# A change to a kernel

A Trainium2 kernel in Tile. Each change is traced through the code before it is run; then its result is given, and at the end why.

## The inputs

From the reference program:

~~~python
D_MODEL = 1024
BATCH = 1
SEQ = 1024
DEPTH = 2
DEC_BATCH = 1
DEC_SEQ = 32
PAST_LEN = 512
CHUNK = 64
Q_BLOCK = 128
MLA_HEADS = 4
MLA_NOPE = 64
MLA_ROPE = 32
MLA_V = 64
MLA_Q_LORA = 384
MLA_KV_LORA = 256
ROPE_THETA = 10000.0
GDN_HEADS = 4
GDN_DK = 128
GDN_DV = 128
CONV_W = 4
FOX_HEADS = 4
FOX_HD = 64
FOX_BIAS_INIT = 3.0
N_MEM = 256
MEM_HEADS = 4
MEM_HD = 128
D_FF = 4 * D_MODEL
ALPHA = (2 * DEPTH) ** 0.25
BETA = (8 * DEPTH) ** -0.25
LN_EPS = 1e-5
RMS_EPS = 1e-6
GDN_QK = GDN_HEADS * GDN_DK
GDN_V = GDN_HEADS * GDN_DV
GDN_CONV_DIM = 2 * GDN_QK + GDN_V
FOX_W = FOX_HEADS * FOX_HD
MLA_W = MLA_HEADS * MLA_V
MIX_WIDTH = MLA_W + GDN_V + FOX_W
MEM_W = MEM_HEADS * MEM_HD
IN_SPLITS = (MLA_Q_LORA, MLA_KV_LORA + MLA_ROPE, GDN_QK, GDN_QK, GDN_V, GDN_V, GDN_HEADS, GDN_HEADS,
             FOX_W, FOX_W, FOX_W, FOX_HEADS)
IN_DIM = sum(IN_SPLITS)
kernel_name = 'hybrid_streaming_encoder_step'
~~~

The reference program's inputs, by name, type and shape:

~~~text
x_prompt: float32 [1, 1024, 1024]
x_sample: float32 [1, 32, 1024]
cache_mla_ckv: float32 [2, 1, 512, 256]
cache_mla_kpe: float32 [2, 1, 512, 32]
cache_fox_k: float32 [2, 1, 512, 4, 64]
cache_fox_v: float32 [2, 1, 512, 4, 64]
cache_fox_logf: float32 [2, 1, 512, 4]
state_gdn: float32 [2, 1, 4, 128, 128]
state_gdn_conv: float32 [2, 1, 3, 1536]
cache_mem_k: float32 [2, 1, 256, 4, 128]
cache_mem_v: float32 [2, 1, 256, 4, 128]
mem_prompt: float32 [1, 256, 1024]
ln_in_g: float32 [1024]
ln_in_b: float32 [1024]
w_in: float32 [2, 1024, 3500]
qa_g: float32 [2, 384]
kva_g: float32 [2, 256]
w_uq: float32 [2, 384, 384]
w_ukv: float32 [2, 256, 512]
gdn_conv_w: float32 [2, 4, 1536]
gdn_a_log: float32 [2, 4]
gdn_dt_bias: float32 [2, 4]
gdn_norm_g: float32 [2, 128]
fox_bf: float32 [2, 4]
w_out: float32 [2, 1024, 1024]
w_xq: float32 [2, 1024, 512]
w_mk: float32 [2, 1024, 512]
w_mv: float32 [2, 1024, 512]
w_xo: float32 [2, 512, 1024]
w_ff1: float32 [2, 1024, 4096]
w_ff2: float32 [2, 4096, 1024]
ln_g: float32 [2, 3, 1024]
ln_b: float32 [2, 3, 1024]
~~~

## The kernel

This version passes the check below. Parts that the changes do not touch are left out, as marked.

~~~python
import math
from contextlib import ExitStack
import numpy as np
import concourse.bass as bass
import concourse.tile as tile
from concourse import mybir
F32 = mybir.dt.float32
F32R = mybir.dt.float32r
BF16 = mybir.dt.bfloat16
AF = mybir.ActivationFunctionType
ALU = mybir.AluOpType
AX = mybir.AxisListType
D = 1024
SEQ = 1024
NS = 32
T = SEQ + NS
PAST = 512
DEPTH = 2
NCH = 3
CW = T // NCH
CHUNKS = [(i * CW, CW) for i in range(NCH)]
ROW = 1062
H = 4
# ... lines 24 to 38 stand in the diff
        self.sb = ctx.enter_context(tc.tile_pool(name="sb", bufs=1))
        self.pp = ctx.enter_context(tc.tile_pool(name="pp", bufs=1, space=bass.MemoryType.PSUM))
# ... lines 41 to 47 stand in the diff
    def nm(self, s):
        self.n += 1
        return f"{s}_{self.n}"
    def tl(self, tag, shape, dt=F32, name="t", bufs=None):
        return self.sb.tile(list(shape), dt, tag=tag, bufs=bufs or self.BUFS[tag], name=self.nm(name))
    def col(self, name, n, bufs=1):
# ... lines 54 to 59 stand in the diff
        return self.dp.tile(shape, dt, name=self.nm(name), tag=name, bufs=2)
    def split(self, hi, lo, src, eng=None):
        self.nc.scalar.copy(hi, src)
        (eng or self.nc.vector).tensor_sub(lo, src, hi.bitcast(F32))
    def mm3(self, ps, lhs, rhs, first, last):
        mm = self.nc.tensor.matmul
        mm(ps, lhs[0], rhs[0], start=first, stop=False)
        mm(ps, lhs[0], rhs[1], start=False, stop=False)
        return mm(ps, lhs[1], rhs[0], start=False, stop=last)
    def unit(self, src, cols=1024, tags="ww"):
        lo, hi = (self.tl(t, [128, 1024], F32R, name="wu", bufs=8 if t == "w" else None) for t in tags)
        for c in range(0, cols, 512):
            raw = self.tl("ws", [128, 512], name="ws")
            self.nc.sync.dma_start(raw, src[:, c:c + 512])
            self.split(hi[:, c:c + 512], lo[:, c:c + 512], raw)
        return hi, lo
    def k3(self, u, nk):
        return [a.rearrange("p (k m) -> p k m", k=nk) for a in u]
    def rsqrt(self, out, x, eps, scale=1.0):
        self.nc.scalar.activation(out, x, AF.Ln, bias=eps, scale=scale)
        self.nc.scalar.activation(out, out, AF.Exp, scale=-0.5)
# ... lines 81 to 84 left out
        nc, I = self.nc, self.I
# ... lines 86 to 111 left out
    def layer_norm(self, Y, g, b, X, c, dst, pe="", n=4):
# ... lines 113 to 129 left out
        some = [(k // 4, slice(k % 4, k % 4 + n)) for k in range(0, 8, n)]
        wide = lambda x: x[:, None, :].to_broadcast([128, n, CW])
        for j, (i, kn) in enumerate(some):
            nc.vector.tensor_sub(Y[i][:, kn, cs], Y[i][:, kn, cs], wide(pm[:, :CW]))
            for k in range(n * j, n * j + n):
# ... lines 135 to 138 left out
                elif k:
# ... lines 140 to 145 left out
        for j, (i, kn) in enumerate(some):
            Yk = Y[i][:, kn, cs]
            nc.vector.tensor_mul(Yk, Yk, wide(rs))
            for k in range(n * j, n * j + n):
                if X is None and c == NCH - 1 and k % 2:
                    nc.vector.tensor_scalar(y(k), y(k), g[:, k:k + 1], b[:, k:k + 1], ALU.mult, ALU.add)
                else:
                    nc.scalar.activation(y(k), y(k), AF.Identity, bias=b[:, k:k + 1], scale=g[:, k:k + 1])
            if X is not None:
                hi, lo = (x[i][:, kn, cs] for x in X)
                self.split(hi, lo, Yk)
# ... lines 157 to 159 left out
    def new_x(self):
        return [[self.tl("u", [128, 4, ROW], F32R, name="X") for _ in range(2)] for _ in range(2)]
    def new_y(self, src, fill=True):
        Y = [self.tl("u", [128, 4, ROW], name="Y") for _ in range(2)]
        if fill:
            for c in range(NCH):
                self.fill_y(Y, src, c)
        return Y
    def fill_y(self, Y, src, c):
        cs = slice(c * CW, (c + 1) * CW)
        for i in range(2):
# ... lines 171 to 177 stand in the diff
            evict(c, ps[:, :CW])
    def xr(self, X):
        return lambda k, c: [x[k // 4][:, k % 4, c * CW:(c + 1) * CW] for x in X]
    def silu(self, y, n):
        nc = self.nc
        t = self.tl("x", [128, ROW], name="sg")[:, :n]
        nc.scalar.activation(t, y, AF.Exp, scale=-1.0)
        nc.scalar.activation(t, t, AF.Ln, bias=1.0)
        nc.scalar.activation(t, t, AF.Exp, scale=-1.0)
        nc.vector.tensor_mul(y, y, t)
    def gates(self, l, misc):
# ... lines 189 to 191 left out
        for t in range(NT + 1):
            n = 128 if t < NT else NS
            nc.tensor.transpose(pt[:n, 32 * t:32 * t + 32], misc[64:96, 128 * t:128 * t + n], self.ident[64:96, 64:96])
        tmp = self.tl("r", [128, 7, 108], name="gt")
# ... lines 196 to 200 left out
        nc.vector.tensor_copy(x3[:, 0:NT], pt3[:, 0:NT, 0:12])
        nc.vector.tensor_copy(x3[:NS, NT:], pt3[:NS, NT:, 0:12])
        b12 = self.prm[:, l * P_LAYER + P_B12:l * P_LAYER + P_B12 + 12]
        nc.vector.tensor_add(x3, x3, b12[:, None, :].to_broadcast([128, 9, 12]))
        nc.vector.scalar_tensor_tensor(ab, x, -1.0, x, ALU.mult, ALU.max)
        nc.scalar.activation(e, ab, AF.Exp, scale=-1.0)
# ... lines 207 to 217 left out
        nc.scalar.activation(b3, m3[:, :, 4:8], AF.Exp)
# ... lines 219 to 221 left out
        nc.gpsimd.dma_start(self.O["logf"][l, 0:SEQ].rearrange("(t p) h -> p t h", p=128), f3[:, 0:NT])
        nc.gpsimd.dma_start(self.O["logf"][l, SEQ:T], f3[:NS, NT])
        ea = S("ea", 4)
        nc.scalar.activation(ea, self.prm[:, l * P_LAYER + P_AL:l * P_LAYER + P_AL + 4], AF.Exp)
# ... lines 226 to 229 left out
        nc.vector.scalar_tensor_tensor(g3, g3, -1.0, ea[:, None, :].to_broadcast([128, 9, 4]), ALU.mult, ALU.mult)
# ... lines 231 to 242 left out
        nc.scalar.activation(eG, G, AF.Exp)
        nc.scalar.activation(eGL, GL, AF.Exp)
        nc.vector.tensor_sub(dk, GL, G)
        nc.scalar.activation(dk, dk, AF.Exp)
# ... lines 247 to 249 left out
        nc.scalar.copy(gr[:36], pr[:36, :128])
# ... lines 251 to 253 left out
    def gdn_proj(self, l, h, X, more=(), park=False):
        nc, I, O = self.nc, self.I, self.O
# ... lines 256 to 262 left out
        def conv(j):
            ct = 4 * j + h
            xp = xps[j]
            nc.gpsimd.dma_start(O["conv"][l, 0, ct], xp[:, 1024:1027])
            nc.gpsimd.dma_start(O["conv"][l, 1, ct], xp[:, 1059:1062])
            y = row(j)[:, :1059]
            cw = lambda i: self.par(l, P_CW, 4 * ct + i)
            nc.scalar.activation(y, xp[:, 0:1059], AF.Copy, scale=cw(0))
            for i in range(1, 4):
                nc.vector.scalar_tensor_tensor(y, xp[:, i:i + 1059], cw(i), y, ALU.mult, ALU.add)
# ... lines 273 to 275 left out
        def evict(j):
            def fn(c, ps):
# ... lines 278 to 280 left out
                nc.scalar.copy(xp[:, 3 + c0:3 + c0 + n], ps[:, :n])
# ... lines 282 to 284 left out
                if n < CW:
                    nc.scalar.copy(xp[:, 1030:1062], ps[:, n:])
            return fn
        if more:
            jobs = list(more)
            for j in range(3):
                xps.append(self.tl("xr"[j % 2], [128, ROW], name="xp"))
                jobs.append((self.k3(self.unit(I["w_in"][l, 4 * h + j]), 8), evict(j)))
            for c in range(NCH):
                for W, ev in jobs:
                    self.proj(W, self.xr(X), 8, ev, [c])
            for j in range(3):
                conv(j)
        else:
            for j in range(3):
                xps.append(self.tl("x", [128, ROW], name="xp"))
# ... lines 301 to 303 left out
        W = self.k3(self.unit(I["w_in"][l, 4 * h + 3]), 8)
        z = row(3)
        self.proj(W, self.xr(X), 8, lambda c, ps: nc.scalar.copy(z[:, c * CW:(c + 1) * CW], ps))
# ... lines 307 to 313 left out
        for j, n in enumerate((1059, 1059, 1059, T)):
# ... lines 315 to 331 left out
        ps = self.ps("s")
# ... lines 333 to 355 left out
        ps = lambda: self.ps("s")[:p, :32 * nt].rearrange("p (t n) -> p t n", t=nt)
# ... lines 357 to 360 left out
        py = ps()
# ... lines 362 to 364 left out
    def gdn_tri(self, h, gt, q, k):
        nc = self.nc
        Gb = self.tl("r", [128, NT, 128], name="Gb")
# ... lines 368 to 382 left out
    def gdn_inverse(self, Nt, beta):
# ... lines 384 to 386 left out
        W, pr, L = v(inv[:, 0:128], 8), v(inv[:, 128:256], 8), v(inv[:, 256:512], 16)
        R, TTw, T64 = v(inv[:, 0:256]), v(inv[:, 256:512]), v(inv[:, 512:1024])
        T, Z = T64[:, :, 0:32], T64[:, :, 32:64]
        TT, D, B = Nt, T, pr
# ... lines 391 to 417 left out
        py = self.level(Z, T, TTw, R, 4, NT)
# ... lines 419 to 460 left out
    def gdn_step(self, S, kT, qT, TT, Pt, kd, vs, eG, eGL, nb2, o, n, first=False):
# ... lines 462 to 488 left out
    def gdn_out(self, l, h, o, rq, z):
# ... lines 490 to 492 left out
        for t in range(NT):
            nc.scalar.activation(scr, o[:, t], AF.Square, scale=rq[:, t:t + 1], accum_out=ss[:, t:t + 1])
        f = self.col("of", 8, 2)
        self.rsqrt(f, ss, self.eps6, scale=1.0 / 128)
        nc.vector.tensor_mul(f, f, rq[:, :NT])
        for t in range(NT):
            nc.vector.tensor_scalar_mul(o[:, t], o[:, t], f[:, t:t + 1])
        for t in range(0, NT, 4):
# ... lines 501 to 503 left out
            for a in range(0, 512, 256):
                c0 = 128 * t + a
                b, raw = self.mix_tile("gq", 256)
                nc.vector.scalar_tensor_tensor(raw, pt[:, a:a + 256], self.par(l, P_GNG), z[:, c0:c0 + 256], ALU.mult, ALU.mult)
# ... lines 508 to 516 left out
    def gdn_head(self, l, h, gt, y):
        nc, O = self.nc, self.O
        q, k, v, z = (y[:, j] for j in range(4))
        if h < 2:
            for j, (a, c) in enumerate(((q, 1027), (k, 1027), (v, 1027), (z, SEQ))):
                nc.scalar.copy(self.samp[:, h, j], a[:, c:c + NS])
        Nt, Pt = self.gdn_tri(h, gt, q, k)
        TT, irk, nb2 = self.gdn_inverse(Nt, gt["beta"][:, :NT, h])
        cols = [128 * t for t in range(NT)]
        with self.tc.issue_after(self.last_inv):
            kd = self.token_major(self.tl("k", [128, NT, 128], name="kd"), k, cols, 128, gt["dk"][:, :, h])
            vs = self.token_major(v[:, :SEQ].rearrange("p (t n) -> p t n", t=NT), v, cols, 128, irk)
# ... lines 529 to 531 left out
        for t in range(NT):
            cs = slice(128 * t, 128 * t + 128)
            S = self.gdn_step(S, k[:, cs], q[:, cs], TT[:, t], Pt[:, t], kd[:, t], vs[:, t],
                              gt["eG"][:, t, h:h + 1], gt["eGL"][:, t, h:h + 1], nb2[:, t:t + 1], o[:, t], 128, first=t == 0)
        nc.gpsimd.dma_start(O["gdn"][l, 0, h], S)
        self.gdn_out(l, h, o, rq, z)
    def gdn_sample(self, l, gt):
        nc, I, O = self.nc, self.I, self.O
# ... lines 540 to 542 left out
        pss = self.ps("s")
        for j in range(2):
            for h in range(H):
                nc.tensor.matmul(pss[:n, 4 * j + h:4 * j + h + 1], sq[:, h, j], self.ones[:, 0:1], start=True, stop=True)
        ss = self.col("sssq", 8)
        nc.vector.memset(ss, 1.0)
        nc.vector.tensor_copy(ss[:n], pss[:n, 0:8])
        self.irk, self.nb2 = self.gdn_norms(ss[:, 4:8], gt["beta"][:, 8])
# ... lines 551 to 554 left out
        Gb, Nt, TT, W = (w[:, j] for j in range(4))
        nc.scalar.dma_start(Gb[:n], gt["gd"][None, 32:36, 0:n].to_broadcast([n, H, n]))
        for h in range(H):
            nc.vector.scalar_tensor_tensor(Gb[:n, h], Gb[:n, h], gt["G"][:n, 8, h:h + 1], self.Mg[:n, :n], ALU.subtract, ALU.min)
        nc.scalar.activation(Gb[:n], Gb[:n], AF.Exp)
# ... lines 560 to 564 left out
        for h in range(H):
            nc.vector.scalar_tensor_tensor(Nt[:n, h], pa[:n, h, 0], self.nb2[:n, h:h + 1], Gb[:n, h], ALU.mult, ALU.mult)
        nc.vector.tensor_mul(Gb[:n], pa[:n, :, 1], Gb[:n])
        x = self.tl("r", [128, 3, H, 32], name="sR")
        Z, R, T, TTw = x[:n, 0], x[:n, 1], x[:n, 2], W[:n]
        at = lambda a: a[:n, None, :].to_broadcast([n, H, 32])
# ... lines 571 to 573 left out
        for i in range(1, 5):
            nc.vector.tensor_mul(Z, Nt[:n], at(self.lev[:, i]))
            py = self.level(Z, T, TTw, R, 1, H)
            if i < 4:
                nc.scalar.copy(T, py)
            nc.vector.transpose(TTw if i < 4 else TT[:n], py)
        return TT, Gb
    def gdn_sample_step(self, l, gt, TT, Gb):
        nc, I, O = self.nc, self.I, self.O
# ... lines 583 to 592 left out
        for src, dst, sc in ((k, kd, lambda h: c(gt["dk"], h)), (v, vs, lambda h: self.irk[:n, h:h + 1])):
# ... lines 594 to 596 left out
            for h in hs:
                nc.scalar.activation(dst[:n, h], pt[:n, h], AF.Copy, scale=sc(h))
        yield
# ... lines 600 to 604 left out
        for h in hs:
            nc.vector.scalar_tensor_tensor(rr[:n, h], pk[:n, h], c(gt["eG"], h), vs[:n, h], ALU.mult, ALU.subtract)
            nc.scalar.activation(o[:n, h], pq[:n, h], AF.Copy, scale=c(gt["eG"], h))
        yield
        p2 = v4(self.ps("o"))
        for h in hs:
            nc.tensor.matmul(p2[:n, h], TT[:n, h], rr[:n, h], start=True, stop=True)
        for h in hs:
            nc.vector.tensor_scalar_mul(vr[:n, h], p2[:n, h], self.nb2[:n, h:h + 1])
        yield
# ... lines 615 to 617 left out
        for h in hs:
            nc.tensor.matmul(p4[:n, h], Gb[:n, h], vr[:n, h], start=True, stop=True)
        for h in hs:
            nc.vector.scalar_tensor_tensor(S[:, h], S[:, h], gt["eGL"][:, 8, h:h + 1], p3[:, h], ALU.mult, ALU.add)
        nc.gpsimd.dma_start(O["gdn"][l, 1].rearrange("h k v -> k h v"), S)
        nc.vector.tensor_add(o[:n], p4[:n], o[:n])
        ss, f = self.col("sss", 4), self.col("sof", 4)
        for h in hs:
            nc.scalar.activation(rr[:n, h], o[:n, h], AF.Square, scale=self.rq[:n, h:h + 1], accum_out=ss[:n, h:h + 1])
        self.rsqrt(f[:n], ss[:n], self.eps6[:n], scale=1.0 / 128)
# ... lines 628 to 630 left out
        yield
        pt = self.ps("t")
        for h in hs:
            nc.tensor.transpose(pt[:, n * h:n * h + n], o[:n, h], self.ident[:n, :n])
        b, raw = self.mix_tile("q", H * n)
        s3 = lambda a: a.rearrange("p (h n) -> p h n", h=H)
        nc.vector.scalar_tensor_tensor(s3(raw), s3(pt[:, :H * n]), self.par(l, P_GNG), z, ALU.mult, ALU.mult)
# ... lines 638 to 665 stand in the diff
            self.later(None)
        if n > 1:
            nc.vector.tensor_add(sm[:, 0], sm[:, 0], sm[:, 1])
        r = self.tl("m", [128, 128], name="ri")
        nc.vector.reciprocal(sm[:, 1], sm[:, 0])
        nc.scalar.copy(r.rearrange("p (h d) -> p h d", h=2), sm[:, 1, :, None].to_broadcast([128, 2, 64]))
        self.later(lambda: self.attend_out(Ps, k0 // 128, r, V, tl, c0))
# ... lines 673 to 676 left out
    def attend_out(self, Ps, kts, r, V, tl, c0):
        nc, tc = self.nc, self.tc
        po = self.ps("o")
        with tc.issue_after(self.last_pv[-2]) if len(self.last_pv) > 1 else ExitStack():
            for k0 in range(0, kts, 2):
                ks = range(k0, min(k0 + 2, kts))
                pt = self.ps("s")
                PT = self.tl("x", [128, 2, 2, 128], name="PT")
                for k in ks:
                    for h in range(2):
                        c = 256 * (k - k0) + 128 * h
                        nc.tensor.transpose(pt[:, c:c + 128], Ps[h][:, 128 * k:128 * k + 128], self.ident)
                m = len(ks)
                nc.scalar.copy(PT[:, :m].rearrange("p i h n -> p (i h n)"), pt[:, :256 * m])
                for k in ks:
                    for h in range(2):
                        nc.tensor.matmul(po[64 * h:64 * h + 64, 0:128], V[k][:, 64 * h:64 * h + 64], PT[:, k - k0, h],
                                         start=k == 0, stop=k == kts - 1)
            mm = nc.tensor.transpose(po[:, 128:256], r, self.ident)
        self.last_pv.append(mm.ins)
        self.nmx += 1
        b, raw = self.mix_tile(("q", "ln", "q", "ln", "q")[self.nmx % 5], 128)
        nc.scalar.copy(raw, po[:, 0:128])
# ... lines 700 to 702 left out
        self.nc.tensor.matmul(ps, self.idb, m, start=False, stop=True)
    def attend_sample(self, kk, q, kn, K, Vn, Vp, mask, scale, tl0):
# ... lines 705 to 711 left out
        P = self.tl("k", [128, ROW], name="sP")
        if mask is not None:
            nc.vector.tensor_add(P[:, 0:n], s2[:, 0:n], mask)
            new = P[:, 0:n]
# ... lines 716 to 720 left out
        nc.vector.tensor_scalar(st[:, 3:4], st[:, 0:1], st[:, 1:2], -scale, ALU.max, ALU.mult)
        nc.scalar.activation(P[:, 512:1024], s1, AF.Exp, bias=st[:, 3:4], scale=scale, accum_out=st[:, 4:5])
        nc.scalar.activation(P[:, 0:n], new, AF.Exp, bias=st[:, 3:4], scale=scale, accum_out=st[:, 5:6])
        nc.vector.tensor_add(st[:, 6:7], st[:, 4:5], st[:, 5:6])
        nc.vector.reciprocal(st[:, 7:8], st[:, 6:7])
        nc.vector.tensor_scalar_mul(P[:, 0:n], P[:, 0:n], st[:, 7:8])
        nc.vector.tensor_scalar_mul(P[:, 512:1024], P[:, 512:1024], st[:, 7:8])
        PT = self.wt([128, 5, 128], "sPT")
        def transposed():
            pt = self.ps("s")
            p2 = self.ps("s")
            for t in range(4):
                nc.tensor.transpose(pt[:, 128 * t:128 * t + 128], P[:, 512 + 128 * t:640 + 128 * t], self.ident)
            nc.tensor.transpose(p2[:n, 0:128], P[:, 0:n], self.ident)
            nc.scalar.copy(PT[:, 0:4], pt)
            nc.vector.tensor_copy(PT[:n, 4], p2[:n, 0:128])
        def out():
# ... lines 738 to 746 left out
            nc.scalar.copy(raw.rearrange("p (a n) -> p a n", a=2), po[:, :, 0:n])
# ... lines 748 to 751 left out
    def rms_chunk(self, raw, n, g):
# ... lines 753 to 762 left out
        self.rsqrt(rs, pv[:, :CW], self.eps6, scale=D / (128.0 * n))
        for i in range(n):
            nc.vector.scalar_tensor_tensor(raw[:, i], raw[:, i], g[:, i:i + 1], rs, ALU.mult, ALU.mult)
# ... lines 766 to 771 left out
    def mla_lora(self, l, X):
        I, L0 = self.I, l * P_LAYER
# ... lines 774 to 779 left out
        for i0, n, g, up in ((20, 3, P_QAG, self.up_q), (23, 2, P_KVG, self.up_kv)):
            if n == 3:
                U = [self.raw_unit(I["w_uq"][l, hp], 768) for hp in range(2)]
            else:
                U = self.raw_unit(I["w_ukv"][l])
            W = [self.k3(self.unit(I["w_in"][l, i0 + i]), 8) for i in range(n)]
            for c in range(NCH):
                raw = self.tl("x", [128, 3, CW], name="lora")
                for i in range(n):
                    self.proj(W[i], self.xr(X), 8, lambda c, ps: self.nc.scalar.copy(raw[:, i], ps), [c])
# ... lines 790 to 797 left out
    def up_q(self, l, U, raw, c):
# ... lines 799 to 802 left out
        for h in range(H):
            W = U[h // 2][:, 384 * (h % 2):384 * (h % 2) + 384].rearrange("p (k m) -> p k m", k=3)
            ps = self.ps("w")
            for k in range(3):
                nc.tensor.matmul(ps[:, :CW], W[:, k], raw[:, k], start=k == 0, stop=k == 2)
            b = self.tl("x", [128, 2, CW], F32R, name="qf")
            hi, lo = b[:, 0], b[:, 1]
            u, f = hi.bitcast(F32), lo.bitcast(F32)
            nc.scalar.copy(f[0:64], ps[0:64, :CW])
# ... lines 812 to 816 left out
            self.split(hi[0:96], lo[0:96], f[0:96])
            nc.gpsimd.dma_start(self.mqd[h, :, :, cs], b[0:96].bitcast(F32))
    def up_kv(self, l, U, raw, c):
        nc, O = self.nc, self.O
        c0, n = c * CW, min(CW, SEQ - c * CW)
        nc.gpsimd.dma_start(O["ckv"][l].rearrange("(i p) t -> p i t", p=128)[:, :, c0:c0 + CW], raw[:, :2])
        wk, wv = (U[:, a:a + 512].rearrange("p (k m) -> p k m", k=2) for a in (0, 512))
        for hp in range(2):
            ps = self.ps("w")
            for k in range(2):
                nc.tensor.matmul(ps[:, :CW], wk[:, k, 128 * hp:128 * hp + 128], raw[:, k], start=k == 0, stop=k == 1)
            b = self.tl("x", [128, 2, CW], F32R, name="kb")
            nc.scalar.copy(b[:, 0, :n], ps[:, :n])
            nc.vector.tensor_sub(b[:, 1, :n], ps[:, :n], b[:, 0, :n].bitcast(F32))
            nc.gpsimd.dma_start(self.mkd[hp, :, :, c0:c0 + n], b[:, :, :n].bitcast(F32))
            if n < CW:
                for hh in range(2):
                    nc.scalar.copy(self.mks[0:64, 2 * hp + hh], ps[64 * hh:64 * hh + 64, n:CW])
                    nc.vector.tensor_copy(self.mks[64:96, 2 * hp + hh], self.kpen[64:96])
# ... lines 836 to 842 left out
            self.park_v(self.mvd[c0 + a:c0 + b], ps, m)
    def mla_past(self, l):
        nc, I = self.nc, self.I
        self.mkp = self.dram("mkp", [2, 128, PAST])
        self.mvp = self.dram("mvp", [PAST, 256])
        U = self.raw_unit(I["w_ukv"][l])
        wk, wv = (U[:, a:a + 512].rearrange("p (k m) -> p k m", k=2) for a in (0, 512))
# ... lines 850 to 856 stand in the diff
            nc.scalar.copy(f, ps)
# ... lines 858 to 864 stand in the diff
            nc.scalar.copy(f, ps[:, :256])
            nc.gpsimd.dma_start(self.mvp[128 * t:128 * t + 128], f)
            yield
    def kpe(self, l, misc):
        nc, I, O = self.nc, self.I, self.O
        tab = self.tl("r", [128, ROW], name="tab")
        nc.sync.dma_start(tab[0:64, :T], I["tab"][0:64])
# ... lines 872 to 877 left out
        nc.gpsimd.dma_start(O["kpe"][l], t[64:96, :T])
        self.kped = self.dram("kped", [32, 2, T])
        nc.scalar.copy(s[64:96, :T], t[64:96, :T])
# ... lines 881 to 886 left out
    def park_v(self, dst, ps, n=128):
        f = self.tl("q", [128, 256], name="vb")
        self.nc.scalar.copy(f[:n], ps[:n, :256])
        self.nc.gpsimd.dma_start(dst, f[:n])
        return f
    def load_v(self, src):
        V = [self.wt([128, 4, 256], "V") for _ in range(2)]
        for i, v in enumerate(V):
# ... lines 895 to 900 left out
    def mla_head(self, h):
        A = self.tl("u", [128, 4, ROW], F32R, name="mlaA")
        hr = slice(64 * (h % 2), 64 * (h % 2) + 64)
        self.nc.sync.dma_start(A[0:96, 0:2, :T].bitcast(F32), self.mqd[h])
        self.nc.sync.dma_start(A[0:64, 2:4, :SEQ].bitcast(F32), self.mkd[h // 2, hr])
        self.nc.sync.dma_start(A[64:96, 2:4, :T].bitcast(F32), self.kped)
        return A
    def mla_sample(self, l):
        nc, I = self.nc, self.I
        K = [self.wt([128, 2, 512], "mlaK") for _ in range(2)]
        for hp in range(2):
            nc.sync.dma_start(K[hp][0:64], self.mkp[hp].rearrange("(a p) n -> p a n", a=2))
            for hh in range(2):
                nc.sync.dma_start(K[hp][64:96, hh], I["kpe_past"][l])
        Vp = self.wt([128, 4, H, 64], "mlaVp")
        nc.sync.dma_start(Vp.rearrange("p t h d -> p t (h d)"), self.mvp.rearrange("(t p) d -> p t d", p=128))
        Vn = self.sample_v(self.mvd[SEQ:T], "mlaVn")
        return lambda: self.attend_sample(96, self.mqs, self.mks, lambda h: K[h // 2][0:96, h % 2], Vn, lambda i, h: Vp[:, i, h],
                                          None, 96.0 ** -0.5, 0)
    def mla_attend(self, hp, A, V, b):
        def scores(a, q0, lo, hi):
            w = max(hi - lo, 256)
            def fn(ps):
                diag = hi == q0 + 128
                self.mm3(ps, [a[0:96, i, q0:q0 + 128] for i in range(2)],
                         [a[0:96, 2 + i, lo:lo + w] for i in range(2)], True, not diag)
                if diag:
                    self.mask(ps[:, hi - lo - 128:hi - lo], self.mmla)
            return hi - lo, w, fn
        self.attend_pair(scores, A, V, 96.0 ** -0.5, hp, hp, b)
# ... lines 931 to 937 stand in the diff
        self.foxd = self.dram("foxd", [4, 128, 2, T])
        self.fsd = self.dram("fsd", [4, 128, NS])
        self.fvd = self.dram("fvd", [T, 256])
        for i in range(4):
            W = self.k3(self.unit(I["w_in"][l, 16 + i]), 8)
            def evict(c, ps):
                cs = slice(c * CW, (c + 1) * CW)
                b = self.tl("x", [128, 2, CW], F32R, name="fb")
                nc.scalar.copy(b[:, 0], ps)
                nc.vector.tensor_sub(b[:, 1], ps, b[:, 0].bitcast(F32))
                nc.gpsimd.dma_start(self.foxd[i, :, :, cs], b.bitcast(F32))
                if i < 2 and c < NCH - 1:
                    return
                f = self.tl("q", [128, CW], name="fqk")
                nc.scalar.copy(f, ps)
                if i >= 2:
                    nc.gpsimd.dma_start(O["fk"][l, 128 * (i - 2):128 * (i - 1), cs], f)
                if c == NCH - 1:
                    nc.gpsimd.dma_start(self.fsd[i], f[:, CW - NS:])
            for c in range(NCH):
                self.proj(W, self.xr(X), 8, evict, [c])
                yield
        us = [self.unit(I["w_fv"][l, i]) for i in range(2)]
# ... lines 961 to 967 stand in the diff
            v = self.park_v(self.fvd[c0:c0 + n], ps, n)
            nc.gpsimd.dma_start(O["fv"][l, c0:c0 + n], v[:n])
            yield
    def fox_cum(self, l, gt):
        nc, I = self.nc, self.I
        f3 = gt["logf"]
# ... lines 974 to 999 left out
        for i, sgn in enumerate((1.0, -1.0)):
# ... lines 1001 to 1006 left out
    def fox_head(self, h):
# ... lines 1008 to 1016 left out
        for i in range(2):
            ld(a[64:68, 2 * i + 1, :SEQ].rearrange("r (t n) -> r t n", t=NT),
               self.frsd[8 * h:8 * h + 8, i].rearrange("t r n -> r t n"))
        return a
    def fox_sample(self, l):
        nc, I, f = self.nc, self.I, self.frd
        ld = nc.sync.dma_start
        K = [self.wt([128, 2, 512], "foxK") for _ in range(2)]
        qs, ks = (self.tl("sqk", [128, H, NS], name="fqs") for _ in range(2))
        nc.vector.memset(qs[64:66], 1.0)
        nc.vector.memset(ks[64:66], 1.0)
        for hp in range(2):
            nc.vector.memset(K[hp][64:66], 1.0)
            for hh in range(2):
                h = 2 * hp + hh
                ld(K[hp][0:64, hh], I["fk_past"][l, hp, 64 * hh:64 * hh + 64])
                ld(K[hp][64:65, hh].rearrange("p (t n) -> p t n", n=128), f[None, 32 + 4 * h:36 + 4 * h, 1, 0:128])
        for x, a in enumerate((qs, ks)):
            for h in range(H):
                ld(a[0:64, h], self.fsd[2 * x + h // 2, 64 * (h % 2):64 * (h % 2) + 64])
            ld(a[65 - x:66 - x], f[None, 0:4, x, 128:160])
        Vp = self.wt([128, 4, H, 64], "foxVp")
        ld(Vp.rearrange("p t h d -> p t (h d)"), I["fv_past"][l].rearrange("(t p) d -> p t d", p=128))
        Vn = self.sample_v(self.fvd[SEQ:T], "foxVn")
        return lambda: self.attend_sample(66, qs, ks, lambda h: K[h // 2][0:66, h % 2], Vn, lambda i, h: Vp[:, i, h],
                                          self.cst[:, C_FXS:C_FXS + NS], 64.0 ** -0.5, 6)
    def fox_attend(self, hp, A, V, b):
        nc = self.nc
        def scores(a, q0, lo, hi):
            w = max(hi - lo, 256)
            def fn(ps):
                diag = hi == q0 + 128
                qc = slice(q0, q0 + 128)
                nc.tensor.matmul(ps, a[:, 0, qc], a[:, 2, lo:lo + w], start=True, stop=False)
                nc.tensor.matmul(ps, a[0:68, 1, qc], a[0:68, 3, lo:lo + w], start=False, stop=not diag)
                if diag:
                    self.mask(ps[:, hi - lo - 128:hi - lo], self.mfox)
            return hi - lo, w, fn
        self.attend_pair(scores, A, V, 64.0 ** -0.5, hp, 6 + hp, b)
    def add_proj(self, Y, units, nk, rhs, ms, chunks=range(NCH), first=True, order=None):
        nc = self.nc
        for m in ms:
            def evict(c, ps):
                y = Y[m // 4][:, m % 4, c * CW:(c + 1) * CW]
                if first:
                    nc.vector.scalar_tensor_tensor(y, y, ALPHA, ps, ALU.mult, ALU.add)
                else:
                    nc.vector.tensor_add(y, ps, y)
            self.proj(units[m], rhs, nk, evict, chunks, order)
    def pair_units(self, src):
        U = []
        for u in range(4):
# ... lines 1069 to 1088 stand in the diff
            b = self.tl("x", [128, 2, 256], F32R, name="mkv")
            self.split(b[:, 0], b[:, 1], f)
            nc.gpsimd.dma_start(self.kvd[l][:, h, 0:512], b.rearrange("p i n -> p (i n)").bitcast(F32))
# ... lines 1092 to 1108 stand in the diff
        P = self.tl("q", [128, 2, 256], name="mP")
        st = self.col("msm", 4, 4)
        mx, sm = st[:, 0:2], st[:, 2:4]
        ps = self.ps("w").rearrange("p (b n) -> p b n", b=2)
        for b in range(2):
            self.mm3(ps[:, b], [x[:, c + 128 * b:c + 128 * b + 128] for x in q], (KV[:, 0], KV[:, 1]), True, True)
        nc.vector.tensor_reduce(mx, ps, axis=AX.X, op=ALU.max)
        nc.vector.tensor_scalar_mul(mx, mx, -scale)
        for b in range(2):
            nc.scalar.activation(P[:, b], ps[:, b], AF.Exp, bias=mx[:, b:b + 1], scale=scale, accum_out=sm[:, b:b + 1])
        nc.vector.reciprocal(sm, sm)
        for b in range(2):
            nc.vector.tensor_scalar_mul(P[:, b], P[:, b], sm[:, b:b + 1])
        return P
    def mem_out(self, P, KV, out):
        nc = self.nc
        pt = self.ps("s")
        for t in range(2):
            for b in range(2):
                nc.tensor.transpose(pt[:, 256 * t + 128 * b:256 * t + 128 * b + 128], P[:, b, 128 * t:128 * t + 128], self.ident)
        PT = self.tl("x", [128, 512], name="mPT")
        nc.scalar.copy(PT, pt)
# ... lines 1131 to 1134 left out
        nc.scalar.copy(out[0], po[:, :256])
        nc.vector.tensor_sub(out[1], po[:, :256], out[0].bitcast(F32))
    def mem_sample(self, l, qs, out):
        nc, I = self.nc, self.I
        n = NS
        scale = 128.0 ** -0.5
        KV = self.tl("u", [128, H, 2, 256], name="KVs")
        nc.sync.dma_start(KV, I["mem_past"][l])
        ps = self.ps("w")
        for h in range(H):
            nc.tensor.matmul(ps[n * h:n * h + n, :256], qs[:, h], KV[:, h, 0], start=True, stop=True, tile_position=(0, n * h))
        P = self.tl("q", [128, 256], name="msP")
        st = self.col("ssm", 8, 2)
        nc.vector.reduce_max(st[:, 0:1], ps[:, :256], axis=AX.X)
        nc.vector.tensor_scalar_mul(st[:, 0:1], st[:, 0:1], -scale)
        nc.scalar.activation(P, ps[:, :256], AF.Exp, bias=st[:, 0:1], scale=scale, accum_out=st[:, 1:2])
        nc.vector.reciprocal(st[:, 1:2], st[:, 1:2])
        nc.vector.tensor_scalar_mul(P, P, st[:, 1:2])
        yield
        pt = self.ps("s")
        for t in range(2):
            nc.tensor.transpose(pt[:, 128 * t:128 * t + 128], P[:, 128 * t:128 * t + 128], self.ident)
        PT = self.tl("q", [128, 256], name="msPT")
        nc.scalar.copy(PT, pt[:, :256])
        yield
# ... lines 1160 to 1165 left out
        nc.scalar.copy(out[0], p3)
        nc.vector.tensor_sub(out[1], p3, out[0].bitcast(F32))
        yield
    def ffn(self, l, X, Y, norm):
        nc, I = self.nc, self.I
        ring = ("rr", "rr", "rr", "kx", "xx")
        n = 0
        for g in range(8):
            hid, evs = [], []
            for j in range(4):
                hh, hl = (self.tl(t, [128, ROW], F32R, name="hid") for t in ring[n % 5])
                n += 1
                hid.append((hh, hl))
# ... lines 1179 to 1184 left out
                if g == 0:
                    evs.append((self.k3(self.unit(I["w_ff1"][l, 4 * g + j]), 8), evict))
                else:
                    self.proj(self.k3(self.unit(I["w_ff1"][l, 4 * g + j]), 8), self.xr(X), 8, evict)
            if g == 0:
                for c in range(NCH):
                    for W, ev in evs:
                        self.proj(W, self.xr(X), 8, ev, [c])
# ... lines 1193 to 1197 left out
            else:
                U = self.pair_units(I["w_ff2"][l, g])
                for c in range(NCH):
                    self.add_proj(Y, U, 4, rhs, range(8), [c], first=False)
                    norm(c)
    def layer(self, l, X, xd, last):
        nc, I, O = self.nc, self.I, self.O
# ... lines 1205 to 1216 stand in the diff
        self.gdn_head(l, 0, gt, y)
        y = self.gdn_proj(l, 1, X)
        self.gdn_head(l, 1, gt, y)
        for h in (2, 3):
            y = self.gdn_proj(l, h, X, park=True)
# ... lines 1222 to 1258 stand in the diff
        def load(ks, c0, c1):
            cs = slice(c0 * CW, c1 * CW)
            for k in ks:
                for x in range(2):
                    nc.sync.dma_start(M[x][k // 4][:, k % 4, cs].bitcast(F32), self.mix[k, :, x, cs])
        def units(m0, m1):
            for m in range(m0, m1):
# ... lines 1266 to 1276 left out
        X = M
        xd = self.dram("xd", [128, 8, T])
        for c in range(NCH):
            self.add_proj(Y, U, 8, self.xr(M), range(8), [c], order=order)
            self.layer_norm(Y, *self.lnp(L0, 0), X, c, xd, ("","","")[c])
        U = [self.k3(self.unit(I["w_xq"][l, h]), 8) for h in range(H)]
        q = [[self.tl("rrrkrrrx"[4 * x + h], [128, ROW], F32R, name="xq") for x in range(2)] for h in range(H)]
        qs = self.tl("sqk", [128, H, NS], name="xqs")
        def evict(h):
            def fn(c, ps):
                cs = slice(c * CW, (c + 1) * CW)
                nc.scalar.copy(q[h][0][:, cs], ps)
                nc.vector.tensor_sub(q[h][1][:, cs], ps, q[h][0][:, cs].bitcast(F32))
                if c == NCH - 1:
                    nc.scalar.copy(qs[:, h], ps[:, CW - NS:])
# ... lines 1292 to 1299 left out
        M = [self.tl("u", [128, H, ROW], F32R, name="mo") for _ in range(2)]
        rest = self.mem_sample(l, qs, [x[:, :, SEQ:T] for x in M])
        Y = self.new_y(xd)
        for g in range(4):
            for h in range(H):
                P = self.mem_scores(q[h], kv[h], 256 * g)
                self.later(lambda P=P, h=h, g=g: self.mem_out(P, kv[h], [x[:, h, 256 * g:256 * g + 256] for x in M]))
                if g > 0:
                    next(rest, None)
        self.later(None)
        U = self.pair_units(I["w_xo"][l])
        X = [[M[x], self.tl("u", [128, 4, ROW], F32R, name="X")] for x in range(2)]
        for c in range(NCH):
            self.add_proj(Y, U, 4, lambda k, c: [x[:, k, c * CW:(c + 1) * CW] for x in M], range(8), [c])
            self.layer_norm(Y, *self.lnp(L0, 1), X, c, None, ("","","q")[c])
        Xn = None if last else self.new_x()
        xd = O["y"].rearrange("(k p) t -> p k t", p=128) if last else self.dram("xd", [128, 8, T])
# ... lines 1317 to 1321 left out
    def run(self):
        with self.tc.manual_schedule(engines={mybir.EngineType.SP}):
            self.consts()
            Y = self.new_y(self.I["xT"], True)
            X = self.new_x()
            xd = self.dram("xd", [128, 8, T])
            self.kvd = {}
            for c in range(NCH):
                self.layer_norm(Y, self.prm[:, P_ING:P_ING + 8], self.prm[:, P_INB:P_INB + 8], X, c, xd, ("sq", "s", "s")[c])
            for l in range(DEPTH):
                X, xd = self.layer(l, X, xd, l == DEPTH - 1)
_OUTS = dict(y=(D, T), ckv=(DEPTH, 256, T), kpe=(DEPTH, 32, T), fk=(DEPTH, 256, T), fv=(DEPTH, T, 256),
             logf=(DEPTH, T, H), gdn=(DEPTH, 2, H, 128, 128), conv=(DEPTH, 2, 12, 128, 3),
             mem_k=(DEPTH, H, 128, 256), mem_v=(DEPTH, 256, 512))
def _constants():
# ... lines 1337 to 1348 left out
    for m in (1, 2, 4, 8, 16):
        lev.append((r[:, None] // (2 * m) == r[None, :] // (2 * m)) & (r[:, None] // m < r[None, :] // m))
# ... lines 1351 to 1364 left out
def _layout(x):
    A = {k: np.asarray(v) for k, v in x.items()}
# ... lines 1367 to 1370 left out
    tok = np.concatenate([A["x_prompt"][0], A["x_sample"][0]], 0)
    out["xT"] = fm(tok.T)
    out["memT"] = fm(A["mem_prompt"][0].T)
# ... lines 1374 to 1389 left out
    L = range(DEPTH)
    w_in = A["w_in"]
# ... lines 1392 to 1397 left out
    out["w_uq"] = np.stack([mtiles(A["w_uq"][l], uq).reshape(2, 2, 128, 384).transpose(0, 2, 1, 3).reshape(2, 128, 768) for l in L])
    ukv = A["w_ukv"].reshape(DEPTH, 2, 128, H, 128)
# ... lines 1400 to 1424 left out
    mv = A["cache_mem_v"][:, 0].reshape(DEPTH, 2, 128, H, 128).transpose(0, 2, 3, 1, 4).reshape(DEPTH, 128, H, 256)
    out["mem_past"] = np.stack([mk, mv], 3)
    return {k: np.ascontiguousarray(v, dtype=np.float32) for k, v in out.items()}
def kernel(**inputs):
# ... lines 1429 to 1432 left out
    arrays, I, O = {}, {}, {}
    for name, a in _layout(inputs).items():
        arrays[f"in_{name}_dram"] = a
        I[name] = nc.dram_tensor(f"in_{name}_dram", a.shape, F32, kind="ExternalInput").ap()
    for name, shape in _OUTS.items():
        O[name] = nc.dram_tensor(f"out_{name}_dram", shape, F32, kind="ExternalOutput").ap()
# ... lines 1439 to 1456 left out
~~~

## The check

Each version is built for the chip and then run in the instruction-level simulator with its race detector on. The run must end, and the outputs must be finite and agree with the reference within bounds. A version can fail by a data race, a semaphore race, a deadlock, NaN or inf, wrong values, a read of memory that it has not written, or a refusal by the build. The simulator fills memory that was never written with NaN and refuses most reads of bytes that still belong to an earlier tile. Tile gives a tile its slot at its first write; tiles of one tag take their slots in the order in which the code first writes them, while other ready work may be reordered; a deadlock over slots is found when the kernel is built. The race detector takes semaphore waits and drains, with what follows from them, as order. Queue order serves between TensorE's matmuls and transposes, except in the row-tile case below; on another engine it does not order a compute instruction's write after an earlier compute instruction's read, whatever the distance. It also counts as data races, when nothing orders them, two engines on one PSUM bank and 32-partition quadrant, reads included; two matmuls from different row tiles of one tiling mode into one bank and quadrant; and two Pool instructions in which different Q7 cores both read or both write the same 16 partitions, the cores being counted from each operand's start partition. A wait on an engine's compute instruction covers its earlier compute instructions. Most reads of SBUF or PSUM bytes last written under another tensor's name are refused, padding included.

## Change 1, to the kernel above

~~~diff
--- before.py
+++ after.py
@@ -24,15 +24,10 @@
 NT = SEQ // 128
 ALPHA = (2 * DEPTH) ** 0.25
 NEG = -1e30
+SCORED = NT * (NT + 1) // 2
 P_LNG, P_LNB, P_QAG, P_KVG, P_CW, P_GNG, P_AL, P_B12, P_LAYER = 0, 24, 48, 51, 53, 101, 102, 106, 118
 P_ING, P_INB, P_N = 2 * P_LAYER, 2 * P_LAYER + 8, 2 * P_LAYER + 16
 C_ID, C_U, C_MG, C_EY1, C_FXS, C_HB, C_N = 0, 128, 256, 384, 416, 448, 450
-def weave(a, b, n):
-    for _ in a:
-        for _ in range(n):
-            next(b, None)
-    for _ in b:
-        pass
 class Net:
     def __init__(self, ctx, tc, I, O):
         self.tc, self.nc, self.I, self.O = tc, tc.nc, I, O
@@ -41,7 +36,8 @@
         self.dp = ctx.enter_context(tc.tile_pool(name="dp", bufs=1, space=bass.MemoryType.DRAM))
         self.n = 0
         self.last_pv = []
-        self.nsc = self.nmx = 0
+        self.nmx = self.npw = 0
+        self.pw = "w"
         self.todo = None
     BUFS = dict(u=6, r=6, k=1, x=4, q=3, gq=1, m=4, ln=2, S=3, sv=1, sqk=2, ws=2)
     PSUM = dict(w=3, s=2, t=1, o=2)
@@ -54,6 +50,9 @@
         return self.sb.tile([128, n], F32, tag="c_" + name, bufs=bufs, name=self.nm(name))
     def ps(self, tag):
         return self.pp.tile([128, 512], F32, tag=tag, bufs=self.PSUM[tag], name=self.nm("ps" + tag))
+    def psw(self):
+        self.npw += 1
+        return self.ps(self.pw[self.npw % len(self.pw)])
     def const(self, shape, dt, name):
         return self.sb.tile(shape, dt, tag=name, bufs=1, name=name)
     def dram(self, name, shape, dt=F32):
@@ -171,7 +170,7 @@
             self.nc.sync.dma_start(Y[i][:, :, cs], src[:, 4 * i:4 * i + 4, cs])
     def proj(self, W, rhs, nk, evict, chunks=range(NCH), order=None):
         for c in chunks:
-            ps = self.ps("w")
+            ps = self.psw()
             order = order or range(nk)
             for k in order:
                 self.mm3(ps[:, :CW], [a[:, k, :] for a in W], rhs(k, c), k == order[0], k == order[-1])
@@ -638,28 +637,43 @@
         self.split(b[:, 0, :H * n], b[:, 1, :H * n], raw)
         for h in hs:
             nc.scalar.dma_start(self.mix[2 + h, :, :, SEQ:T], b[:, :, n * h:n * h + n].bitcast(F32))
+    def fill(self, n, *gens):
+        def run():
+            done = 0
+            k = yield
+            for g in gens:
+                for _ in g:
+                    done += 1
+                    while done * 2 * SCORED >= n * k and k < 2 * SCORED:
+                        k = yield
+            while True:
+                yield
+        g = run()
+        next(g)
+        return g
     def attend(self, heads, V, scale, tl, c0):
         nc = self.nc
         st = self.col("sm", 16, 3)
         mx, sm, nm = (st[:, a:a + 4].rearrange("p (i h) -> p i h", i=2) for a in (0, 4, 8))
         nm = nm[:, 0]
         n = len(heads[0])
-        pss = {}
+        Ps = []
         for h, pieces in enumerate(heads):
+            pss = []
             for i, (nk, w, fn) in enumerate(pieces):
-                self.nsc += 1
-                ps = pss[h, i] = self.ps("wwwto"[self.nsc % 5])
+                ps = self.ps("w")
                 fn(ps[:, :w])
                 nc.vector.reduce_max(mx[:, i, h:h + 1], ps[:, :nk], axis=AX.X)
-        if n > 1:
-            nc.vector.tensor_max(mx[:, 0], mx[:, 0], mx[:, 1])
-        nc.vector.tensor_scalar_mul(nm, mx[:, 0], -scale)
-        Ps = []
-        for h, pieces in enumerate(heads):
+                pss.append(ps)
+            m = mx[:, :, h:h + 1]
+            if n > 1:
+                nc.vector.tensor_scalar(nm[:, h:h + 1], m[:, 0], m[:, 1], -scale, ALU.max, ALU.mult)
+            else:
+                nc.vector.tensor_scalar_mul(nm[:, h:h + 1], m[:, 0], -scale)
             P = self.tl("r", [128, ROW], name="P")
             k0 = 0
             for i, (nk, w, fn) in enumerate(pieces):
-                nc.scalar.activation(P[:, k0:k0 + nk], pss[h, i][:, :nk], AF.Exp, bias=nm[:, h:h + 1], scale=scale,
+                nc.scalar.activation(P[:, k0:k0 + nk], pss[i][:, :nk], AF.Exp, bias=nm[:, h:h + 1], scale=scale,
                                      accum_out=sm[:, i, h:h + 1])
                 k0 += nk
             Ps.append(P)
@@ -850,7 +864,7 @@
         raw = self.tl("x", [128, 2, 512], name="ckp")
         nc.sync.dma_start(raw, I["ckv_past"][l])
         for hp in range(2):
-            ps = self.ps("w")
+            ps = self.psw()
             for k in range(2):
                 nc.tensor.matmul(ps, wk[:, k, 128 * hp:128 * hp + 128], raw[:, k], start=k == 0, stop=k == 1)
             f = self.tl("q", [128, 512], name="kf")
@@ -858,7 +872,7 @@
             nc.gpsimd.dma_start(self.mkp[hp], f)
             yield
         for t in range(4):
-            ps = self.ps("w")
+            ps = self.psw()
             for k in range(2):
                 nc.tensor.matmul(ps[:, :256], raw[:, k, 128 * t:128 * t + 128], wv[:, k], start=k == 0, stop=k == 1)
             f = self.tl("q", [128, 256], name="vf")
@@ -931,7 +945,7 @@
     def attend_pair(self, scores, A, V, scale, hp, tl, b):
         ke = 128 * b + 128
         cut = (0, ke) if ke <= 512 else (0, ke // 2, ke)
-        heads = [[scores(a, 128 * b, lo, hi) for lo, hi in zip(cut, cut[1:])] for a in A[2 * hp:2 * hp + 2]]
+        heads = [[scores(a, 128 * b, lo, hi) for lo, hi in zip(cut, cut[1:])] for a in A]
         self.attend(heads, [V[t // 4][:, t % 4, 128 * hp:128 * hp + 128] for t in range(NT)], scale, tl, 128 * b)
     def fox_proj(self, l, X):
         nc, I, O = self.nc, self.I, self.O
@@ -961,7 +975,7 @@
         for t in range(NT + 1):
             n = 128 if t < NT else NS
             c0 = 128 * t
-            ps = self.ps("w")
+            ps = self.psw()
             for k in range(8):
                 w = [a[:, 256 * (k % 4):256 * (k % 4) + 256] for a in us[k // 4]]
                 self.mm3(ps[:n, :256], [x[k // 4][:, k % 4, c0:c0 + n] for x in X], w, k == 0, k == 7)
@@ -1069,20 +1083,16 @@
             a = [x.rearrange("p (m k n) -> p m k n", m=2, k=4) for x in self.unit(src[u])]
             U += [[x[:, i] for x in a] for i in range(2)]
         return U
-    def mem_load(self):
-        M = [self.tl("r", [128, 4, 256], name="ms") for _ in range(2)]
-        for i in range(2):
-            self.nc.sync.dma_start(M[i], self.I["memT"][:, 4 * i:4 * i + 4])
-        return M
-    def mem_kv(self, l, M):
+    def mem_kv(self, l):
         nc, I, O = self.nc, self.I, self.O
         self.kvd[l] = self.dp.tile([128, H, 768], F32, name=f"kvd_{l}", tag=f"kvd_{l}", bufs=1)
-        mt = lambda k: M[k // 4][:, k % 4]
+        M = self.tl("u", [128, 8, 256], name="ms")
+        nc.sync.dma_start(M, I["memT"])
         for h in range(H):
             W = self.raw_unit(I["w_mk"][l, h]).rearrange("p (k m) -> p k m", k=8)
-            ps = self.ps("w")
+            ps = self.psw()
             for k in range(8):
-                nc.tensor.matmul(ps[:, :256], W[:, k], mt(k), start=k == 0, stop=k == 7)
+                nc.tensor.matmul(ps[:, :256], W[:, k], M[:, k], start=k == 0, stop=k == 7)
             f = self.tl("q", [128, 256], name="mk")
             nc.scalar.copy(f, ps[:, :256])
             nc.gpsimd.dma_start(O["mem_k"][l, h], f)
@@ -1092,17 +1102,16 @@
             yield
         for i in range(2):
             W = [self.raw_unit(I["w_mv"][l, i, j]).rearrange("p (k m) -> p k m", k=4) for j in range(2)]
-            ps = self.ps("w").rearrange("p (t n) -> p t n", t=2)
             for t in range(2):
+                ps = self.psw()
                 for k in range(8):
-                    nc.tensor.matmul(ps[:, t], mt(k)[:, 128 * t:128 * t + 128], W[k // 4][:, k % 4], start=k == 0, stop=k == 7)
-            f = self.tl("q", [128, 2, 256], name="mv")
-            nc.scalar.copy(f, ps)
-            nc.gpsimd.dma_start(O["mem_v"][l, :, 256 * i:256 * i + 256].rearrange("(t p) n -> p t n", p=128), f)
-            for t in range(2):
+                    nc.tensor.matmul(ps[:, :256], M[:, k, 128 * t:128 * t + 128], W[k // 4][:, k % 4], start=k == 0, stop=k == 7)
+                f = self.tl("q", [128, 256], name="mv")
+                nc.scalar.copy(f, ps[:, :256])
+                nc.gpsimd.dma_start(O["mem_v"][l, 128 * t:128 * t + 128, 256 * i:256 * i + 256], f)
                 nc.gpsimd.dma_start(self.kvd[l][:, 2 * i:2 * i + 2, 512 + 128 * t:640 + 128 * t],
-                                    f[:, t].rearrange("p (h n) -> p h n", h=2))
-            yield
+                                    f.rearrange("p (h n) -> p h n", h=2))
+                yield
     def mem_scores(self, q, KV, c):
         nc = self.nc
         scale = 128.0 ** -0.5
@@ -1205,12 +1214,9 @@
         L0 = l * P_LAYER
         self.mix = self.dram("mix", [8, 128, 2, T])
         self.samp = self.tl("samp", [128, H, 4, NS], name="samp", bufs=1)
-        M = self.mem_load()
         W = self.k3(self.unit(I["w_misc"][l]), 8)
         misc = self.tl("x", [128, ROW], name="misc")
         y = self.gdn_proj(l, 0, X, [(W, lambda c, ps: nc.scalar.copy(misc[:, c * CW:(c + 1) * CW], ps))])
-        for _ in self.mem_kv(l, M):
-            pass
         gt = self.gates(l, misc)
         self.kpe(l, misc)
         self.fox_cum(l, gt)
@@ -1222,37 +1228,36 @@
             self.gdn_head(l, h, gt, y)
         TT, Gb = self.gdn_sample(l, gt)
         self.mla_lora(l, X)
-        weave(self.fox_proj(l, X), self.mla_past(l), 1)
+        self.pw = "to"
+        fill = self.fill(21 + 6, self.fox_proj(l, X), self.mla_past(l))
+        step = self.gdn_sample_step(l, gt, TT, Gb)
         Vm = self.load_v(self.mvd)
-        A = [self.mla_head(h) for h in range(H)]
-        ms = self.mla_sample(l)
-        step = self.gdn_sample_step(l, gt, TT, Gb)
         for hp in range(2):
-            rest = ()
+            A = [self.mla_head(2 * hp + i) for i in range(2)]
             for b in range(NT):
                 self.mla_attend(hp, A, Vm, b)
-                if hp == 1 and b == 1:
-                    rest = ms()
-                elif rest:
-                    rest[0]()
-                    rest = rest[1:]
+                fill.send(hp * SCORED + (b + 1) * (b + 2) // 2)
                 if hp and b > 1:
                     next(step, None)
         for _ in step:
             pass
         Vf = self.load_v(self.fvd)
+        ms = self.mla_sample(l)
         A = [self.fox_head(h) for h in range(H)]
-        fs = self.fox_sample(l)
-        rest = ()
+        fill = self.fill(8, self.mem_kv(l))
+        rest = ms()
         for hp in range(2):
             for b in range(NT):
-                self.fox_attend(hp, A, Vf, b)
-                if hp == 0 and b == 3:
+                self.fox_attend(hp, A[2 * hp:2 * hp + 2], Vf, b)
+                fill.send(hp * SCORED + (b + 1) * (b + 2) // 2)
+                if hp == 0 and b == 5:
+                    fs = self.fox_sample(l)
                     rest = fs()
                 elif rest:
                     rest[0]()
                     rest = rest[1:]
         self.later(None)
+        self.pw = "w"
         M = self.new_x()
         U = {}
         order = (2, 3, 4, 5, 0, 1, 6, 7)
~~~

### Trace

**Step 1. The hunks in order.**
- `SCORED = NT*(NT+1)//2` = 36; `weave` is gone.
- `nsc` is replaced by `npw` and `pw`. `psw()` picks the PSUM tag for projections: "w" normally, "t"/"o" while `pw = "to"`.
- `proj`, `mla_past`, `fox_proj` and `mem_kv` use `psw`.
- New generator `fill`.
- `attend`: scores go to tag "w" only (3 banks), with max, exp and P done per head.
- `attend_pair` iterates over all of `A`; callers pass two heads.
- `mem_kv` holds its input in one "u" tile instead of two "r" tiles, and uses one PSUM tile per `t`.
- `layer`: `mem_kv` moves into fox attention, `fox_proj` and `mla_past` into MLA attention. MLA heads load in pairs. `mla_sample` runs after `step`, and `fox_sample` at `b == 5`.

**Step 2. Does `fill` finish its work before the readers?** `next(g)` stops at the first `k = yield`.
- Items: `fox_proj` yields 4*3 + 9 = 21, `mla_past` 2 + 4 = 6, so n = 27.
- First send k=1: done=1, 72 >= 27, pause. k=3: 72 >= 81 is false, so done=2, 144 >= 81, pause.
- Middle, k=36: 27*36 = 972, so done = 14.
- Last send: k = 36+36 = 72. `k < 2 * SCORED` is false, so nothing pauses and both generators run out, ending at `while True: yield`.

`foxd`, `fvd`, `mkp` and `mvp` are therefore all written in code before `load_v(self.fvd)`, `mla_sample` and `fox_head`. For memory, n = 8 against H=4 yields plus 2*2 = 8; the last send is again 72. `kvd[l]` is complete before the part after `later(None)` that loads `kv`. The order holds.

**Step 3. "u" slots, six.** X holds 4 until `fox_proj` ends. `A = [self.mla_head(2 * hp + i) ...]` holds 2, total 6. For hp=1 the two new heads need hp=0's two back; their readers are the score matmuls, all traced earlier. The deferred `attend_out(Ps, ..., V, ...)` reads no A. The last fox item comes when 27k/72 exceeds 20, well inside hp=1, and waits on no "u" slot. Fox heads then take 4 and `M` of `mem_kv` 1, total 5. At its end `new_x` takes 4 slots whose previous readers are traced. Would a "u" tile in `gdn_sample_step` overfill this? Its allocations (lines 583 to 592) are left out; nothing printed shows one.

**Step 4. SP queue.** SP is scheduled manually in code order. The hp=1 head loads wait on hp=0 scores. Those need only earlier head loads and "w" PSUM tiles freed by exps. Unit loads of `fill` in hp=0 stand earlier on the queue. No SP instruction waits for a later SP instruction.

**Step 5. SBUF "w", eight slots.**
- MLA phase: Vm 2, a `W` unit 2, then `us` 4: 8 with the last W, which has its readers traced. `mla_past` takes one after `us` is done.
- At the change of phase the last `attend_out` is still deferred and holds Vm (2). Vf 2, K 2 and Vp 1 make 7. `fox_attend` at b=0 runs the deferred call, freeing Vm. Then `mem_kv` takes 1 and sPT 1: 7.
- At b=5: Vf 2, fox K 2, Vp 1, sPT 1, mem 1: 7. From done=5 the memory items hold 2, when k=37; fs started at b=5 and has had its calls at b=6 and 7.

`sample_v`'s tag is not printed; `sv=1` exists for it by its look. Even one more from "w" gives 8. No overflow.

**Step 6. Do the thunks of `ms` all run before `rest = fs()`?** Calls can occur at b=0,1,2,3,4: five turns. The printed thunks are `transposed` and `out`; the returned sequence is in lines left out. Two named functions fit in five turns. `fs` has 2 + 8 turns. With a single "k" slot for sP and two "sqk", `fox_sample` at b=5 comes after the `ms` readers, so its tiles can take those slots.

**Step 7. Does keeping `mqs` and `mks` through `step` block it?** Before, `ms()` was called at hp=1, b=1, before the first `next(step)` at b=2. Now their readers follow the whole of `step`. If `step` allocated from the same tag, with both slots held, it would block. The tags of `mqs`, `mks` and of `step`'s tiles are in omitted lines. This stays a risk without a printed fault. Tags "k" and "sv", by contrast, are freer during `step` than before.

**Step 8. PSUM.** "w" 3, "s" 2, "t" 1, "o" 2 = 8 banks, unchanged. With b=7 a head has two pieces: head 0 takes w0 and w1, head 1 takes w2 and then w0 after head 0's exp. That exp needs `nm[:, h:h+1]`, computed now before head 1. No cycle. `psw` tiles on "t"/"o" are evicted before each yield; of `step`'s tiles, `p2`, `pk` and `pq` are consumed before theirs; `po` is local to `attend_out`. With one slot in "t", each holder frees it by traced code. Each projection group has a whole bank, so its `start=True` clears no neighbour's bits (the Trainium skill, PSUM page). The old `mem_v` pair sharing a bank is now separate.

**Step 9. New arithmetic.** `m = mx[:, :, h:h+1]` is [128,2,1]; `m[:, 0]` and `m[:, 1]` are [128,1]. `tensor_scalar(..., -scale, ALU.max, ALU.mult)` gives -scale*max, the same form as in `attend_sample`. With n=1 only `m[:, 0]`, which was written, is read. All in SBUF, both scalars fp32. `sm` is filled for both heads before the add and reciprocal. `later(None)` keeps its place, so P live in "r" stays at 3 (two deferred, one new).

**Step 10. Memory operands.** `M` [128,8,256] is 8 KiB inside a u slot of 16,992 bytes; `memT` has k from 0 to 7. `ps[:, :256]` = M token block times W. `f` [128,256] goes to `mem_v` rows 128t, columns 256i, and to `kvd` heads 2i, 2i+1 at 512+128t: the same bytes as before. "q" holds at most 2 KiB tiles, released per item.

**Step 11. "x", four slots.** `ckp` stays through `mla_past`; beside it comes PT. `mla_past` begins near k=57 (b=5, hp=1), when `step` has had several turns. Printed holders stay at three or fewer; what `step` itself keeps is omitted.

**Step 12. Weighing.** No printed line gives a fault. The riskiest new access is `mla_sample` and `load_v` reading DRAM made inside `fill`; `k < 2 * SCORED` at the final send closes it. What remains is slot pressure from hidden tiles of `step` in "u", "x" or "sqk", which would show as a build deadlock. The forecast is a pass, with deadlock as the alternative.

Verdict before the run: it passes the check (chance of passing: 73 in 100).

### Result

The version passed the check.

## Why change 1 passed

A near version deadlocked:

~~~text
DeadlockException: Deadlock detected!
Tile fqs_1201_7264 (needed by I-7266, InstMemset from kernel.py::1039) is waiting for a slot of tag 'sqk' of pool 'sb' (bufs=2); all of that tag's slots are held by ks_631_4195, qs_630_4194.
Tile psw_828_5314 (needed by I-5315, InstMatmult from kernel.py::65) is waiting for a slot of tag 'w' of pool 'pp' (bufs=3); all of that tag's slots are held by psw_825_5298, psw_826_5303, psw_827_5309.
Tile mlaA_931_5946 (needed by I-5947, InstDMACopy from kernel.py::917) is waiting for a slot of tag 'u' of pool 'sb' (bufs=6); all of that tag's slots are held by X_4_96, X_5_97, X_6_98, X_7_99, mlaA_764_5003, mlaA_765_5007.
[cut]
~~~

From that version to this one:

~~~diff
--- before.py
+++ after.py
@@ -37,5 +37,5 @@
         self.n = 0
         self.last_pv = []
-        self.nsc = self.nmx = self.npw = 0
+        self.nmx = self.npw = 0
         self.pw = "w"
         self.todo = None
@@ -658,20 +658,21 @@
         nm = nm[:, 0]
         n = len(heads[0])
-        pss = {}
+        Ps = []
         for h, pieces in enumerate(heads):
+            pss = []
             for i, (nk, w, fn) in enumerate(pieces):
-                self.nsc += 1
-                ps = pss[h, i] = self.ps("w")
+                ps = self.ps("w")
                 fn(ps[:, :w])
                 nc.vector.reduce_max(mx[:, i, h:h + 1], ps[:, :nk], axis=AX.X)
-        if n > 1:
-            nc.vector.tensor_max(mx[:, 0], mx[:, 0], mx[:, 1])
-        nc.vector.tensor_scalar_mul(nm, mx[:, 0], -scale)
-        Ps = []
-        for h, pieces in enumerate(heads):
+                pss.append(ps)
+            m = mx[:, :, h:h + 1]
+            if n > 1:
+                nc.vector.tensor_scalar(nm[:, h:h + 1], m[:, 0], m[:, 1], -scale, ALU.max, ALU.mult)
+            else:
+                nc.vector.tensor_scalar_mul(nm[:, h:h + 1], m[:, 0], -scale)
             P = self.tl("r", [128, ROW], name="P")
             k0 = 0
             for i, (nk, w, fn) in enumerate(pieces):
-                nc.scalar.activation(P[:, k0:k0 + nk], pss[h, i][:, :nk], AF.Exp, bias=nm[:, h:h + 1], scale=scale,
+                nc.scalar.activation(P[:, k0:k0 + nk], pss[i][:, :nk], AF.Exp, bias=nm[:, h:h + 1], scale=scale,
                                      accum_out=sm[:, i, h:h + 1])
                 k0 += nk
~~~

The riskiest point is the narrowing of score tiles from `"wwwto"` to `self.ps("w")`, a tag with `w=3`. From b = 4 (ke = 640) `cut` has two pieces, so two heads need four score tiles. Now `pss = []` and `P` stand inside the head loop. Each head takes two tiles, computes its own `nm[:, h:h + 1]` and reads them in its exps. Head 0's exps therefore need nothing from head 1, and head 1's second tile can take a slot that they free.

The near version took all four from "w" before one `tensor_max` and one `nm` over both heads. Its message shows this: `psw_828_5314` waits while `psw_825_5298`, `psw_826_5303` and `psw_827_5309` hold the three slots. Their exps needed `nm`, which needed the maximum of the fourth tile. The waits on 'u' and 'sqk' likely follow: the hp = 0 heads and the older `qs`/`ks` could not be released behind the stalled attention.

The rule comes from the check's text (a slot is given at first write; slot deadlocks are found at build) and from the message. In the starting kernel the rotation over "w", "t" and "o" protected the same up-front order: four consecutive picks need at most three "w" slots and one each of "t" and "o".

On a chip. No chip run of this version is shown, and a pass in the simulator leaves that open.

The trace in hindsight. The forecast was right. Step 8 decided it: head 0 holds two tiles, head 1 takes the third and then one freed by head 0's exp, which needs only head 0's `nm`.

Step 9's "`later(None)` keeps its place" is false as to the scores: head 1's score matmuls used to precede the first `later(None)` and now follow it. Its count of three live P tiles is right.

The counts in steps 2, 5 and 6 recompute: 14 items at k = 36, three more at the last send to reach 27, done = 5 at k = 37, and five turns for the `ms` calls.

Steps 3, 5, 6, 7 and 11 leaned on left-out lines; step 5 also guessed the tag of `sample_v`. The pass settles that these slots cause no build deadlock, not what the tags are.

To carry over. When tiles of a loop are moved onto one PSUM tag, count how many are written before the first instruction that releases one, at the largest block, and check that the release depends on no tile still waiting for a slot.
